# A change to a kernel

A Trainium2 kernel in raw Bass. Each change is traced through the code before it is run; then its result is given, and at the end why.

## The inputs

From the reference program:

~~~python
D_MODEL = 2048
BATCH = 1
SEQ = 512
DEPTH = 1
DEC_BATCH = 8
DEC_SEQ = 4
PAST_LEN = 4096
PAGE_SIZE = 128
HEAD = 128
D_MIX = D_MODEL
D_A = D_MIX // 4
D_B = D_MIX // 4
D_C = D_MIX - D_A - D_B
H_A = D_A // HEAD
DQ_A = HEAD // 2
DV_A = HEAD
H_B = D_B // HEAD
DH_B = HEAD
CMP_BLOCK = 64
N_SEL = 16
WINDOW = 512
H_C = D_C // HEAD
DQK_C = HEAD // 2
DV_C = HEAD
CONV_W = 4
MLSTM_CHUNK = 64
Q_BLOCK = 128
EPS = 1e-6
IN_WIDTHS = (
    H_A * 2 * DQ_A, H_A * 2 * DQ_A, D_A, D_A,
    D_B, 6 * DH_B, 3 * H_B, D_B,
    2 * H_C * DQK_C, D_C, 2 * H_C, D_C, D_C,
)
N_IN = sum(IN_WIDTHS)
kernel_name = 'hybrid_diffattn_nsa_mlstm_step'
_drawn_inputs = setup_inputs
def setup_inputs(seed: int = 0) -> dict:
    key = jax.random.key(seed)
    ks = jax.random.split(key, 32)
    n_pages = PAST_LEN // PAGE_SIZE
    used = DEC_BATCH * n_pages
    n_pool = used + max(1, used // 4)
    win_buf = min(WINDOW, PAST_LEN)
    nrm = jax.random.normal
    inp = {}
    inp['x_prompt'] = nrm(ks[0], (BATCH, SEQ, D_MODEL), jnp.float32)
    inp['x_sample'] = nrm(ks[1], (DEC_BATCH, DEC_SEQ, D_MODEL), jnp.float32)
    inp['cache_a_kv'] = nrm(ks[2], (DEPTH, n_pool, PAGE_SIZE, 2, H_A, HEAD), jnp.float32)
    inp['cache_b_kv'] = nrm(ks[3], (DEPTH, n_pool, PAGE_SIZE, 4, DH_B), jnp.float32)
    inp['state_b_win'] = nrm(ks[4], (DEPTH, DEC_BATCH, win_buf, 2, DH_B), jnp.float32)
    inp['state_c_conv'] = nrm(ks[5], (DEPTH, DEC_BATCH, CONV_W - 1, 2 * H_C * DQK_C), jnp.float32)
    inp['state_c_C'] = 0.1 * nrm(ks[6], (DEPTH, DEC_BATCH, H_C, DV_C, DQK_C), jnp.float32)
    inp['state_c_n'] = 0.1 * nrm(ks[7], (DEPTH, DEC_BATCH, H_C, DQK_C), jnp.float32)
    inp['state_c_m'] = nrm(ks[8], (DEPTH, DEC_BATCH, H_C), jnp.float32)
    perm = jax.random.permutation(ks[9], n_pool)
    inp['page_table'] = perm[:used].reshape(DEC_BATCH, n_pages).astype(jnp.int32)
    inp['norm_g'] = 1.0 + 0.02 * nrm(ks[10], (DEPTH, D_MODEL), jnp.float32)
    inp['w_in'] = nrm(ks[11], (DEPTH, D_MODEL, N_IN), jnp.float32) * D_MODEL ** -0.5
    inp['w_out'] = nrm(ks[12], (DEPTH, D_MIX, D_MODEL), jnp.float32) * D_MIX ** -0.5
    inp['a_qk_g'] = 1.0 + 0.02 * nrm(ks[13], (DEPTH, 2, DQ_A), jnp.float32)
    inp['a_lambda'] = 0.1 * nrm(ks[14], (DEPTH, 4, DQ_A), jnp.float32)
    inp['a_out_g'] = 1.0 + 0.02 * nrm(ks[15], (DEPTH, DV_A), jnp.float32)
    inp['b_qk_g'] = 1.0 + 0.02 * nrm(ks[16], (DEPTH, 4, DH_B), jnp.float32)
    inp['b_cmp_w'] = (1.0 + 0.1 * nrm(ks[17], (DEPTH, 2, CMP_BLOCK), jnp.float32)) / CMP_BLOCK
    inp['c_conv_w'] = nrm(ks[18], (DEPTH, CONV_W, 2 * H_C * DQK_C), jnp.float32) * CONV_W ** -0.5
    inp['c_conv_b'] = 0.02 * nrm(ks[19], (DEPTH, 2 * H_C * DQK_C), jnp.float32)
    gate_noise = 0.1 * nrm(ks[20], (DEPTH, 2, H_C), jnp.float32)
    inp['c_gate_b'] = gate_noise + jnp.array([0.0, 3.0], jnp.float32)[None, :, None]
    inp['c_out_g'] = 1.0 + 0.02 * nrm(ks[21], (DEPTH, DV_C), jnp.float32)
    return inp
def setup_inputs(seed=0):
    import zlib
    import numpy as np
    out = dict(_drawn_inputs(seed))
    spreads = {}
    factors = {'cache_b_kv': 6.674,
     'a_qk_g': 3.63,
     'a_out_g': 8.0,
     'b_qk_g': 4.117,
     'b_cmp_w': 8.0,
     'c_out_g': 8.0}
    for name, (base, spread) in spreads.items():
        noise = np.random.default_rng([zlib.crc32(name.encode()), seed]).standard_normal(out[name].shape)
        drawn = base * np.exp(spread * noise) if base else spread * noise
        out[name] = __import__('jax').numpy.asarray(drawn.astype(out[name].dtype))
    for name, factor in factors.items():
        out[name] = (out[name] * factor).astype(out[name].dtype)
    return out
~~~

## The kernel

This version passes the check below. Parts that the changes do not touch are left out, as marked.

~~~python
from contextlib import ExitStack
import concourse.bass as bass
from concourse import mybir
F32 = mybir.dt.float32
I32 = mybir.dt.int32
F32R = mybir.dt.float32r
ACT = mybir.ActivationFunctionType
ALU = mybir.AluOpType
AX_X = mybir.AxisListType.X
P = 128
D = 2048
KC = D // P
SEQ = 512
DB, DT = 8, 4
NS = DB * DT
ROWS = SEQ + NS
PT = SEQ // P
TILES = [(P * t, P) for t in range(PT)] + [(SEQ, NS)]
N_IN = 7964
HEAD = 128
HA, HB, HC = 4, 4, 8
# ... lines 22 to 27 left out
WIN = 512
# ... lines 29 to 38 left out
C_BG, C_CIF, C_CQK, C_CV = 2816, 2828, 2844, 3868
C_AZ, C_Z = 4892, [6428, 7452]
T_AQ, T_AK, T_AV, T_BQ, T_KC = 0, 512, 1024, 1536, 2048
T_VC, T_KS, T_VS, T_KW, T_VW = 2176, 2304, 2432, 2560, 2688
TW = 2816
# ... lines 44 to 47 left out
class Stage:
# ... lines 49 to 65 left out
    def sems(self, name, n):
        return [self.sem(f"{name}{i}") for i in range(n)]
# ... lines 68 to 74 left out
class Projection:
    PC, RING, NP = 2, 4, KC // 2
    SLOTS = len(SLABS) * NP
    def __init__(self, nc, d, k, s):
        self.nc, self.d, self.k = nc, d, k
        PC, RING = self.PC, self.RING
# ... lines 81 to 91 left out
        self.w_loaded = s.sems("w_loaded", RING)
# ... lines 93 to 97 left out
        self.pages_loaded = s.sems("pages_loaded", 2)
        self.pages_used = s.sem("pages_used")
        self.pooled_out = s.sem("pooled_out")
        self.product_ready = s.sems("product_ready", 3)
        self.evacuated = s.sems("evacuated", 5)
        self.stored = s.sems("stored", 5)
# ... lines 104 to 112 left out
    def stores(j):
        return sum(1 for x in range(j) if x not in CO)
# ... lines 115 to 118 left out
        return sum(n for _, n in SLABS[j])
# ... lines 120 to 131 left out
        _, ids = self.nc.values_load_multi_w_load_instructions(
            self.table[0:1, 4 * q:4 * q + 4], engines=[mybir.EngineType.SP],
            min_val=0, max_val=self.d.cache_b.shape[0] - 1)
# ... lines 135 to 137 left out
    def store(self, sp, j):
        n, at = self.width(j), sum(self.width(x) for x in range(j))
        for t, (r0, rows) in enumerate(TILES[:PT]):
            sp.wait_ge(self.evacuated[t], j + 1)
            sp.dma_start(self.d.proj[r0:r0 + rows, at:at + n], self.out[:, t, 0:n]).then_inc(self.stored[t], 16)
        sp.wait_ge(self.evacuated[4], j + 1)
        for i in range(4):
            sp.dma_start(self.d.proj[SEQ:ROWS, at + n // 4 * i:at + n // 4 * (i + 1)],
                         self.out4[NS * i:NS * i + NS, 0:n // 4]).then_inc(self.stored[4], 16)
# ... lines 147 to 159 left out
    def sp_end(self, sp):
        self.store(sp, len(SLABS) - 1)
        for t in range(5):
            sp.wait_ge(self.stored[t], (16 if t < PT else 64) * self.stores(len(SLABS)))
# ... lines 164 to 177 left out
    def act_slot(self, act, g):
# ... lines 179 to 184 left out
        if j >= AZ:
            for t in range(5):
# ... lines 187 to 190 left out
                else:
                    self.wait_product(act, j, t)
                    act.wait_ge(self.stored[t], (16 if t < PT else 64) * self.stores(j))
# ... lines 194 to 196 left out
        for t in (1, 3):
# ... lines 198 to 201 left out
            if j:
                act.wait_ge(self.stored[t], 16 * j)
# ... lines 204 to 213 left out
    def dve_slot(self, dve, g):
# ... lines 215 to 235 left out
        for t in (0, 2):
            dve.wait_ge(self.product_ready[t], j + 1)
            if j:
                dve.wait_ge(self.stored[t], 16 * j)
# ... lines 240 to 242 left out
        if j:
            dve.wait_ge(self.stored[4], 64 * j)
# ... lines 245 to 304 left out
class Norms:
    BEGIN = 51
    def __init__(self, nc, d, k, host, x, sq, s):
        self.d, self.k, self.host, self.sq = d, k, host, sq
        flat = x[:].rearrange("p t n -> p (t n)")
        self.rows = [flat[:, TW * i:TW * i + TW] for i in range(3)]
# ... lines 311 to 319 left out
        self.tile_loaded = s.sems("n_tile_loaded", 5)
# ... lines 321 to 330 left out
        self.normed = s.sem("n_normed")
        self.stored = s.sems("n_stored", 5)
        self.win_stored = s.sem("n_win_stored")
    def heads(self, t):
        rows = TILES[t][1]
        T = self.rows[t % 3]
        v = lambda c0, n, w: T[0:rows, c0:c0 + n * w].rearrange("p (h w) -> p h w", w=w)
# ... lines 338 to 396 stand in the diff
            act.activation(self.exps[:], self.dots[:], ACT.Exp).then_inc(self.exped, 1)
        t, late = divmod(g - self.BEGIN, 2)
        if not 0 <= t < 5:
            return
        rows = TILES[t][1]
        if late:
# ... lines 403 to 406 left out
        act.wait_ge(self.tile_loaded[t], 16)
# ... lines 408 to 410 left out
        for v, _, _ in self.heads(t):
# ... lines 412 to 415 left out
    def dve(self, dve, g, step):
        ss, k = self.ss, self.k
        if g == self.BEGIN - 3:
# ... lines 419 to 424 left out
        if g == self.BEGIN - 1:
# ... lines 426 to 428 left out
        t, late = divmod(g - self.BEGIN - 2, 2)
        if 0 <= t < 5 and late == 0:
            rows = TILES[t][1]
# ... lines 432 to 438 left out
        t, late = divmod(g - self.BEGIN - 1, 2)
# ... lines 440 to 447 left out
def project(nc, d, k, a, end):
    with Stage(nc, "px") as s:
# ... lines 450 to 457 left out
        x_loaded = s.sems("x_loaded", 5)
# ... lines 459 to 466 left out
        norms = Norms(nc, d, k, a, x, sq, s)
        parts = [(t, q) for t in range(5) for q in range(4)]
        tp = [a.ps[4 + i][:, :].rearrange("p (c r) -> p c r", c=4) for i in range(4)]
        def load_x(eng, t):
            r0, rows = TILES[t]
            if t < PT:
                eng.dma_start(x[:, t, :], d.x_prompt[r0:r0 + rows, :]).then_inc(x_loaded[t], 16)
# ... lines 474 to 476 left out
        with nc.Block() as block:
            @block.sync
            def _(sp):
# ... lines 480 to 491 left out
                a.load_pages(sp, 0)
# ... lines 493 to 500 stand in the diff
                pool.wait_ge(made, 1)
# ... lines 502 to 506 left out
                norms.pool_begin(pool)
# ... lines 508 to 513 left out
                for n, (t, q) in enumerate(parts):
# ... lines 515 to 518 left out
                norms.pool(pool)
            @block.scalar
            def _(act):
                load_x(act, 1)
                load_x(act, 3)
                for n, (t, q) in enumerate(parts):
# ... lines 525 to 595 left out
class Blocks:
    def __init__(self, nc, d, k, s):
# ... lines 598 to 621 left out
        self.g_loaded = s.sem("b_g_loaded")
# ... lines 623 to 627 left out
        self.normed = s.sem("b_normed")
# ... lines 629 to 652 left out
        self.p_stored = s.sems("b_p_stored", 2)
    def pool(self, pool):
        d = self.d
        pool.dma_start(self.g[:], d.b_qk_g[1, :].partition_broadcast(NBLK)).then_inc(self.g_loaded, 16)
# ... lines 657 to 663 left out
        for h in range(1 - HB, HB):
            pool.affine_select(out=self.same[:], in_=self.same[:], compare_op=ALU.not_equal, fill=1.0,
                               base=DT * h, pattern=[[-1, P]], channel_multiplier=1).then_inc(self.masks_ready, 1)
# ... lines 667 to 682 left out
    def pe(self, pe):
# ... lines 684 to 689 left out
        for _ in range(4):
            yield
        pe.wait_ge(self.normed, 1)
# ... lines 693 to 710 left out
        for _ in range(3):
# ... lines 712 to 766 left out
        for _ in range(5):
# ... lines 768 to 780 left out
    def dve(self, dve):
# ... lines 782 to 785 left out
        rows = lambda x0, n: k.attT[:, x0:x0 + n, SEQ:ROWS]
# ... lines 787 to 800 left out
        dve.wait_ge(self.g_loaded, 16)
# ... lines 802 to 809 left out
        dve.tensor_tensor(self.kc[:], self.kc[:], self.g[:].unsqueeze(1).broadcast_to([NBLK, DB + 1, HEAD]),
                          ALU.mult).then_inc(self.normed, 1)
# ... lines 812 to 874 left out
def prompt_attend(nc, d, k):
    units = []
    for t in range(PT):
        for h in range(HA):
# ... lines 879 to 882 left out
    for u, (t, sec, _, _, p0, vcol) in enumerate(units):
        if sec == 0 and p0 == 0:
            continue
        head = (u % 16) // 2 if sec == 0 else (u % 16) % 4
# ... lines 887 to 895 stand in the diff
        w = s.sb("w", [P, 2, 512])
# ... lines 897 to 903 left out
        po = [s.ps(f"po{i}", [P, 4, HEAD]) for i in range(2)]
        blocks = Blocks(nc, d, k, s)
        row_banks = (blocks.cx, blocks.cy)
        made = s.sem("made")
        rows_loaded = s.sems("rows_loaded", 5)
        row_turned = s.sem("row_turned")
        row_copied = s.sem("row_copied")
        scored = s.sem("scored")
        maxed = s.sem("maxed")
# ... lines 913 to 921 left out
        stored = s.sems("stored", 2)
        NA = [sum(1 for v in pvs[:i] if v[2] == 0) for i in range(NV + 1)]
        def tile(t):
            return k.rows_p[:, t, :] if t < PT else k.rows_s[:, :]
        with nc.Block() as block:
            @block.sync
# ... lines 928 to 934 stand in the diff
                    sp.dma_start(d.o_att[P * t:P * t + P, 512 * sec:512 * sec + 512],
                                 o[:, c % 2, :]).then_inc(stored[c % 2], 16)
                for b in range(2):
                    sp.wait_ge(stored[b], 8 * NSEC)
# ... lines 939 to 946 left out
            @block.tensor
# ... lines 948 to 955 stand in the diff
                        for c in range(4 * q, min(4 * q + 4, XCH)):
# ... lines 957 to 1015 left out
            def _(act):
# ... lines 1017 to 1025 left out
                def copy_rows(t):
                    r0, rows = TILES[t]
# ... lines 1028 to 1047 left out
            def _(dve):
# ... lines 1049 to 1077 left out
                def finish(i):
# ... lines 1079 to 1081 left out
                    if c >= 2:
                        dve.wait_ge(stored[c % 2], 16 * (c // 2))
# ... lines 1084 to 1112 left out
def decode_attend(nc, d, k):
    NG, RING = PAGES // 4, 4
# ... lines 1115 to 1119 left out
    NA, NB_ = NG + 1, NG + 3
    NC = NA + NB_
# ... lines 1122 to 1128 left out
    a_of = {n: a for a, n in enumerate(a_steps)}
    with Stage(nc, "da") as s:
# ... lines 1131 to 1134 left out
        kT = s.sb("kT", [P, 2, HA + 1, 512])
# ... lines 1136 to 1139 left out
        pT = s.sb("pT", [P, 2, 4, HA, 8])
# ... lines 1141 to 1155 left out
        late = s.sb("late", [8, DB * NS + 8])
        both = s.sb("both", [P, 4 * HA])
# ... lines 1158 to 1161 left out
        oo = s.sb("oo", [4 * HA, 3, DB, HEAD])
        tp = [s.ps(f"tp{i}", [P, 4, P]) for i in range(2)]
        sa = [s.ps(f"sa{i}", [P, 512]) for i in range(2)]
        sbp = s.ps("sb", [P, 512])
        pt = s.ps("pt", [P, 4, P])
# ... lines 1167 to 1173 stand in the diff
        spread = s.sem("spread")
        dve_step = s.sem("dve_step")
# ... lines 1176 to 1204 left out
        stored = s.sem("stored")
        def a_col(what, p):
            return p if what == "page" else NG
        with nc.Block() as block:
            @block.sync
            def _(sp):
                sp.dma_start(table[:], d.page_table.rearrange("(a b) n -> a (b n)", a=1)).then_inc(table_loaded, 16)
                sp.wait_ge(table_loaded, 16)
                for n, (b, what, p) in enumerate(steps):
                    if what == "page":
# ... lines 1215 to 1218 left out
                        if m >= RING:
                            old = next(x for x in range(N) if steps[x][1] == "page"
                                       and steps[x][0] * NG + steps[x][2] == m - RING)
# ... lines 1222 to 1230 stand in the diff
                        sp.dma_start(pw[:, b % 2, :, :], d.b_win[b, :, :].rearrange(
                            "(i p) n -> p i n", p=P)).then_inc(win_loaded[b % 2], 16)
                place = d.o_att[SEQ:ROWS, :].rearrange("(b t) n -> t b n", t=DT)
                sp.wait_ge(out_act, 3)
                sp.wait_ge(out_dve, 3)
                for x in range(3):
                    for h in range(HA):
                        c = 512 * x + HEAD * h
                        sp.dma_start(place[:, :, c:c + HEAD], oo[4 * h:4 * h + 4, x, :, :]).then_inc(stored, 16)
                sp.wait_ge(stored, 16 * 3 * HA)
            @block.gpsimd
            def _(pool):
                for v in (hot, late, late_w, both, four):
# ... lines 1244 to 1253 left out
                v = late[0:4, 0:DB * NS].rearrange("p (b n) -> p b n", b=DB)
# ... lines 1255 to 1259 left out
                v = late[0:4, DB * NS:DB * NS + 4]
                pool.affine_select(out=v, in_=v, compare_op=ALU.is_gt, fill=NEG, base=0,
                                   pattern=[[1, 4]], channel_multiplier=-1).then_inc(made, 1)
                v = late[:, DB * NS + 4:DB * NS + 5]
# ... lines 1264 to 1266 left out
                for c in range(2):
                    pool.affine_select(out=v, in_=v, compare_op=ALU.not_equal, fill=1.0, base=-4 * c,
                                       pattern=[[-32, HA], [-1, 4]], channel_multiplier=1).then_inc(made, 1)
# ... lines 1270 to 1275 left out
            def _(pe):
                def turn(n, x):
# ... lines 1278 to 1286 stand in the diff
                        m, i = turns[at - 2]
                        before = sum(1 for _, y in turns[:at - 1] if y % 2 == i % 2)
                        pe.wait_ge(act_copied if i % 2 == 0 else dve_copied, before)
                    for c in range(4):
                        src = (pw[:, b % 2, c, 0:HEAD] if what == "win" else
                               pa[:, (b * NG + p) % RING, c, HEAD * j:HEAD * j + HEAD] if j < HA else
# ... lines 1293 to 1295 left out
                def score(n):
# ... lines 1297 to 1299 left out
                    if what != "win":
# ... lines 1301 to 1303 left out
                        for h in range(HA):
                            out, keys = (sa[a % 2][32 * h:32 * h + 32, :], kT[:, n % 2, h, :]) if what == "page" else \
# ... lines 1306 to 1310 left out
                    for i in range(4):
                        if what == "new":
                            for x in range(2):
                                last = pe.matmul(sbp[32 * i:32 * i + 32, NS * x:NS * x + NS], k.qb[:, b, :],
                                                 k.keys_s[:, HA + x, :], start=True, stop=True)
                        else:
                            last = pe.matmul(sbp[32 * i:32 * i + 32, 0:P], k.qb[:, b, :],
                                             kT[:, n % 2, HA, P * i:P * i + P], start=True, stop=True)
                    last.then_inc(scored_b, 1)
                def turn_p(n):
                    b, what, p = steps[n]
                    if what != "win":
# ... lines 1323 to 1325 left out
                        if what == "page":
# ... lines 1327 to 1479 left out
            def _(dve):
# ... lines 1481 to 1538 left out
                def finish(b, part):
# ... lines 1540 to 1560 left out
                    elif part in (2, 3):
                        c0, c1 = ((0, NA), (S0, NC))[part - 2]
# ... lines 1563 to 1566 left out
                    else:
                        c0, c1 = groups[part - 4]
# ... lines 1569 to 1615 left out
def hosted(nc, host, first, last, guest):
    def beats(part, g):
        for _ in range(4 if g % host.NP < host.NP - 1 else 0):
            next(part, None)
    with nc.Block() as block:
        @block.sync
        def _(sp):
            part = guest.sp(sp)
            for g in range(first, last):
                host.sp_slot(sp, g)
                beats(part, g)
            for _ in part:
                pass
            if last == host.SLOTS:
                host.sp_end(sp)
        @block.gpsimd
        def _(pool):
            for _ in guest.pool(pool):
                pass
        @block.scalar
        def _(act):
            part = guest.act(act)
            for g in range(first, last):
                host.act_slot(act, g)
                beats(part, g)
            for _ in part:
                pass
        @block.vector
        def _(dve):
            part = guest.dve(dve)
            for g in range(first, last):
                host.dve_slot(dve, g)
                beats(part, g)
            for _ in part:
                pass
        @block.tensor
        def _(pe):
            part = guest.pe(pe)
            for g in range(first, last):
                host.pe_slot(pe, g, part)
            for _ in part:
                pass
class Convolve:
# ... lines 1659 to 1661 left out
    def __init__(self, nc, d, k, host, s):
        self.d, self.k, self.host = d, k, host
# ... lines 1664 to 1669 left out
        self.xs = s.sb("xs", [P, 8, DB, DT + 3])
        self.sig = s.sb("sig", [P, 2, ROWS])
        self.gin = s.sb("gin", [P, 5, 2 * HC])
# ... lines 1673 to 1675 left out
        self.x_loaded = s.sems("x_loaded", 3)
        self.w_loaded = s.sem("w_loaded")
        self.g_loaded = s.sem("g_loaded")
# ... lines 1679 to 1691 left out
        self.stored = s.sem("stored")
    def tp(self, n):
        return self.banks[n % 2][:, :].rearrange("p (c r) -> p c r", c=4)
    def sp(self, sp):
        d, CQ = self.d, C_CQK
        def load_x(t):
            r0, rows = TILES[t]
            if t >= 3:
                sp.wait_ge(self.turned, 4 + 2 * (t - 2))
            sp.dma_start(self.x[0:rows, t % 3, :], d.proj[r0:r0 + rows, CQ:CQ + QKC]).then_inc(self.x_loaded[t % 3], 16)
        sp.dma_start(self.old[32:36, :], d.c_conv_w).then_inc(self.w_loaded, 16)
        sp.dma_start(self.old[36:37, :], d.c_conv_b.unsqueeze(0)).then_inc(self.w_loaded, 16)
# ... lines 1704 to 1730 stand in the diff
        return iter(())
    def pe(self, pe):
        k = self.k
        for n, (what, t, h) in enumerate(self.JOBS):
# ... lines 1735 to 1739 left out
            elif what == "old":
                src, rows = self.old, 3 * DB
            else:
                pe.wait_ge(self.x_loaded[t % 3], 16 * (t // 3 + 1))
                src, rows = self.x[:, t % 3, :], TILES[t][1]
# ... lines 1745 to 1753 left out
        pe.wait_ge(self.g_loaded, 96)
        for a in range(2):
            pe.wait_ge(self.copied, self.N - 1 + a)
            for t in range(PT):
                last = pe.transpose(self.banks[a][0:HC, P * t:P * t + P], self.gin[:, t, HC * a:HC * a + HC], k.ident[:])
            last.then_inc(self.g_turned, 1)
            yield
        for a in range(2):
            last = pe.transpose(self.banks[2][0:HC, NS * a:NS * a + NS], self.gin[0:NS, 4, HC * a:HC * a + HC],
# ... lines 1763 to 1765 left out
        for _ in range(self.TAPS + 4 + 2):
            yield
        for t, (r0, rows) in enumerate(TILES):
# ... lines 1769 to 1779 left out
        for _ in range(self.START + self.N - 4 + 3):
# ... lines 1781 to 1785 left out
        for _ in range(self.TAPS):
# ... lines 1787 to 1793 left out
    def dve(self, dve):
# ... lines 1795 to 1797 left out
        for n, (what, t, h) in enumerate(self.JOBS):
# ... lines 1799 to 1826 left out
        for x in range(32):
# ... lines 1828 to 1830 left out
            outs = ((k.qkT[:, c, 0:SEQ], self.xp[:, c, j:j + SEQ]),
                    (k.qkT[:, c, SEQ:ROWS].rearrange("p (b t) -> p b t", b=DB), self.xs[:, c, :, j:j + DT]))
# ... lines 1833 to 1851 left out
        for t, (r0, rows) in enumerate(TILES):
# ... lines 1853 to 1856 left out
        dve.wait_ge(self.k_copied, 5)
# ... lines 1858 to 1866 stand in the diff
        self.ones = s.sb("ones8", [HC, P])
# ... lines 1868 to 1887 left out
        self.v_loaded = s.sems("v_loaded", 2)
# ... lines 1889 to 1920 left out
    def sp(self, sp):
        d, V = self.d, self.V
# ... lines 1923 to 1928 stand in the diff
            yield
        for u, (c, hf) in enumerate(self.UNITS):
            for _ in range(self.UNITBEATS):
                yield
            sp.wait_ge(self.h_ready, u + 1)
            sp.dma_start(d.h_c[P * c:P * c + P, 512 * hf:512 * hf + 512],
                         self.h_out[:].rearrange("p h n -> p (h n)")).then_inc(self.h_stored, 16)
            if hf and c + 2 < PT:
                load_v(c + 2)
        yield
        sp.wait_ge(self.fin, 1)
        for x in range(4):
            sp.dma_start(d.C_p[2 * x:2 * x + 2].rearrange("y v n -> v y n"),
                         self.w[:, x, :].rearrange("p (y n) -> p y n", y=2)).then_inc(self.out_stored, 16)
        for y in range(2):
            sp.dma_start(d.n_p[y:HC:2, :].rearrange("x n -> n x").unsqueeze(2),
                         self.S[DC * y:DC * y + DC, :, HEAD:V],
                         allow_slow_non_contiguous=True).then_inc(self.out_stored, 16)
        sp.dma_start(d.m_p.unsqueeze(1), self.m[:]).then_inc(self.out_stored, 16)
        sp.wait_ge(self.out_stored, 16 * 7)
        sp.wait_ge(self.h_stored, 16 * len(self.UNITS))
# ... lines 1950 to 1964 left out
    def pe(self, pe):
        k, V = self.k, self.V
        for _ in range(3):
# ... lines 1968 to 1970 left out
        for c in range(PT):
# ... lines 1972 to 1974 left out
            for x in range(3):
# ... lines 1976 to 1981 stand in the diff
        pe.wait_ge(self.w_exped, 1)
# ... lines 1983 to 1989 left out
        for u, (c, hf) in enumerate(self.UNITS):
# ... lines 1991 to 2022 left out
            for x in range(4):
                h = 4 * hf + x
                rows = slice(DC * (h % 2), DC * (h % 2) + DC)
                out = (self.bx, self.by)[x % 2][:, V * (x // 2):V * (x // 2) + V]
# ... lines 2027 to 2034 stand in the diff
            last = pe.transpose(self.bx[:, P * x:P * x + P], self.S[:, x, 0:HEAD], k.ident[:])
        last.then_inc(self.turned, 1)
        yield
    def act(self, act):
        for _ in range(3):
            yield
        small = self.bx[:, 0:3 * HC].rearrange("p (x h) -> p x h", x=3)
        for c in range(PT):
            act.wait_ge(self.r_turned, c + 1)
            act.activation(self.col[:, c, 0, :], small[:, 0, :], ACT.Copy)
            act.activation(self.col[:, c, 1:3, :], small[:, 1:3, :], ACT.Exp).then_inc(self.r_copied, 1)
# ... lines 2046 to 2051 stand in the diff
        for u, (c, hf) in enumerate(self.UNITS):
            act.wait_ge(self.scored, u + 1)
# ... lines 2054 to 2059 left out
            for _ in range(self.UNITBEATS):
                yield
    def dve(self, dve):
# ... lines 2063 to 2100 left out
        for c in range(PT):
            if c + 1 < PT:
                rows(c + 1)
            else:
                dve.wait_ge(self.cs_exped, 1)
# ... lines 2106 to 2111 stand in the diff
                              ALU.mult).then_inc(self.q_scaled, 1)
            if x == 0:
# ... lines 2114 to 2123 left out
        for u, (c, hf) in enumerate(self.UNITS):
# ... lines 2125 to 2153 left out
                              ALU.add).then_inc(self.state_ready, 1)
            if u + 1 < len(self.UNITS):
# ... lines 2156 to 2162 stand in the diff
    V = HEAD + 1
    START = 8
    def __init__(self, nc, d, k, host, s):
        self.d, self.k = d, k
        self.bx, self.by, self.bz = host.ps[5], host.ps[6], host.ps[7]
# ... lines 2168 to 2192 left out
        self.c0 = s.sb("c0", [P, DB, HC, DC])
# ... lines 2194 to 2232 left out
    def sp(self, sp):
        d = self.d
        sp.dma_start(self.m[:], d.c_m.rearrange("b h -> h b"), allow_slow_non_contiguous=True).then_inc(self.st_loaded, 16)
        sp.dma_start(self.n0[:], d.c_n.rearrange("b (x y) n -> (b x) (y n)", y=2)).then_inc(self.st_loaded, 16)
        sp.dma_start(self.n0b[:], d.c_n).then_inc(self.st_loaded, 16)
        for i in range(DB):
            sp.dma_start(self.c0[:, i, :, :], d.c_C[i].rearrange("h v n -> v h n")).then_inc(self.st_loaded, 16)
        new = d.proj[SEQ:ROWS, C_CV:C_CV + HC * HEAD].rearrange("r (x y n) -> r x y n", x=4, y=2)
        sp.dma_start(self.v[:], d.proj[SEQ:ROWS, C_CV:C_CV + HC * HEAD].rearrange("r (h n) -> r h n", h=HC)
                     ).then_inc(self.v_loaded, 16)
        for x in range(4):
            sp.dma_start(self.vq[NS * x:NS * x + NS, :, 0:HEAD], new[:, x, :, :]).then_inc(self.v_loaded, 16)
        for _ in range(self.START + 19):
            yield
        sp.wait_ge(self.h_ready, 2)
        for x in range(4):
            sp.dma_start(d.h_c[SEQ:ROWS, 2 * HEAD * x:2 * HEAD * x + 2 * HEAD],
                         self.h_out[NS * x:NS * x + NS, :, :].rearrange("p y n -> p (y n)")).then_inc(self.h_stored, 16)
        for _ in range(HC + 2):
            yield
        sp.wait_ge(self.fin, 1)
        for i in range(DB):
            sp.dma_start(d.C_s[i].rearrange("h v n -> v h n"), self.c0[:, i, :, :]).then_inc(self.out_stored, 16)
        sp.dma_start(d.n_s, self.n0b[:]).then_inc(self.out_stored, 16)
        sp.dma_start(d.m_s, self.bh[:, 1, :]).then_inc(self.out_stored, 16)
        sp.wait_ge(self.out_stored, 16 * (DB + 2))
        sp.wait_ge(self.h_stored, 64)
    def pool(self, pool):
# ... lines 2261 to 2278 left out
        pool.affine_select(out=batch, in_=batch, compare_op=ALU.is_ge, fill=NEG, base=0,
                           pattern=[[-DT, 32], [0, DT]], channel_multiplier=1).then_inc(self.made, 1)
        pool.wait_ge(self.made, 10)
        pool.affine_select(out=self.blk[:], in_=self.blk[:], compare_op=ALU.is_ge, fill=0.0, base=0,
                           pattern=[[-DT, DB]], channel_multiplier=1).then_inc(self.made, 1)
        pool.wait_ge(self.made, 11)
        pool.affine_select(out=self.blk[:], in_=self.blk[:], compare_op=ALU.is_ge, fill=0.0, base=DT - 1,
                           pattern=[[DT, DB]], channel_multiplier=-1).then_inc(self.made, 1)
# ... lines 2287 to 2289 left out
        for _ in range(self.START):
# ... lines 2291 to 2360 left out
        for _ in range(self.START):
# ... lines 2362 to 2365 left out
        for _ in range(DB):
# ... lines 2367 to 2378 left out
    def dve(self, dve):
# ... lines 2380 to 2382 left out
        for _ in range(self.START - 4):
# ... lines 2384 to 2386 left out
        for i in range(DB):
            r = slice(DT * i, DT * i + DT)
            dve.tensor_tensor_scan(self.b[:, r], self.ones[:, 0:DT], k.gates_s[:, 1, r], 0.0, ALU.mult, ALU.add).then_inc(
# ... lines 2390 to 2477 left out
def output(nc, d, k):
# ... lines 2479 to 2482 left out
    RING, AHEAD = 4, 2
    TURN = [PT, 0, 1, 2, 3]
    LAST = len(TURN) - 1
    Q = SLAB // 4
    with Stage(nc, "ou") as s:
# ... lines 2488 to 2509 left out
        hc_loaded = s.sems("hc_loaded", 2)
        att_loaded = s.sems("att_loaded", 2)
        zab_loaded = s.sems("zab_loaded", 2)
        zc_loaded = s.sems("zc_loaded", 2)
        w_loaded = s.sems("w_loaded", RING)
        x_loaded = s.sems("x_loaded", 5)
# ... lines 2516 to 2530 left out
        product_ready = s.sems("product_ready", 3)
        y_ready = s.sems("y_ready", 5)
        stored = s.sems("stored", 5)
# ... lines 2534 to 2539 left out
        with nc.Block() as block:
            @block.sync
            def _(sp):
                def load_tile(u):
                    r0, rows = TILES[TURN[u]]
# ... lines 2545 to 2547 left out
                    sp.dma_start(hc[0:rows, i, :], d.h_c[r0:r0 + rows, :]).then_inc(hc_loaded[i], 16)
                    sp.dma_start(att[0:rows, i, :], d.o_att[r0:r0 + rows, :]).then_inc(att_loaded[i], 16)
                    sp.dma_start(zab[0:rows, i, :], d.proj[r0:r0 + rows, C_AZ:C_AZ + 1024]).then_inc(zab_loaded[i], 16)
                    for x in range(2):
                        sp.dma_start(zc[0:rows, i, 512 * x:512 * x + 512],
                                     d.proj[r0:r0 + rows, C_Z[x]:C_Z[x] + 512]).then_inc(zc_loaded[i], 16)
# ... lines 2554 to 2559 left out
                def load_x(j, t):
                    r0, rows = TILES[t]
                    if j:
                        sp.wait_ge(stored[t], 16 * j)
                    sp.dma_start(out[:, t, :], d.x_prompt[r0:r0 + rows, SLAB * j:SLAB * j + SLAB]).then_inc(x_loaded[t], 16)
                def store(j, t):
                    r0, rows = TILES[t]
                    sp.wait_ge(y_ready[t], j + 1)
                    if t < PT:
                        sp.dma_start(d.y_p[r0:r0 + rows, SLAB * j:SLAB * j + SLAB], out[:, t, :]).then_inc(stored[t], 16)
                        return
                    for i in range(4):
                        sp.dma_start(d.y_s[:, SLAB * j + Q * i:SLAB * j + Q * i + Q],
                                     out4[NS * i:NS * i + NS, j, :]).then_inc(stored[t], 16)
# ... lines 2574 to 2604 left out
                for t in range(5):
                    sp.wait_ge(stored[t], (16 if t < PT else 64) * NSL)
# ... lines 2607 to 2625 left out
            def _(act):
                def norms(u):
# ... lines 2628 to 2630 left out
                    for h in range(HC):
                        act.activation(sq[0:rows, HA + h, :], hc[0:rows, i, HEAD * h:HEAD * h + HEAD], ACT.Square,
                                       accum_out=ss[0:rows, t, HA + h:HA + h + 1]).then_inc(squared, 1)
# ... lines 2634 to 2637 left out
                    act.wait_ge(squared, (HA + HC) * (u + 1))
# ... lines 2639 to 2832 left out
def stages(nc, d, k, s):
    k.eps = s.sb("eps", [P, 1])
    with Stage(nc, "mx") as m:
# ... lines 2836 to 2838 left out
        k.pkv = m.sb("pkv", [P, DB, HEAD])
# ... lines 2840 to 2846 stand in the diff
                k.gates_s = c.sb("gates_s", [HC, 2, NS])
                with Stage(nc, "mi") as m2:
                    k.qkT = m2.sb("qkT", [P, 8, ROWS])
                    k.k_rows = m2.sb("k_rows", [P, 5, HC * DC])
# ... lines 2851 to 2861 stand in the diff
            k.rows_s = a.sb("rows_s", [NS, TW])
            k.qa = a.sb("qa", [P, DB, HA, 32])
            k.qb = a.sb("qb", [P, DB, 32])
            k.keys_s = a.sb("keys_s", [P, HA + 2, NS])
            k.selb = a.sb("selb", [P, DB, PAGES // 4, 2])
            with Stage(nc, "ap") as p:
                k.attT = p.sb("attT", [P, XCH, ROWS])
                k.rows_p = p.sb("rows_p", [P, PT, TW])
# ... lines 2870 to 2878 left out
OUTPUTS = [(1, SEQ, D), (DB, DT, D), (1, 1, SEQ, 2, HA, HEAD), (1, DB, DT, 2, HA, HEAD),
           (1, 1, SEQ, 4, HEAD), (1, DB, DT, 4, HEAD), (1, 1, WIN, 2, HEAD), (1, DB, WIN, 2, HEAD),
           (1, 1, 3, QKC), (1, DB, 3, QKC), (1, 1, HC, HEAD, DC), (1, DB, HC, HEAD, DC),
           (1, 1, HC, DC), (1, DB, HC, DC), (1, 1, HC), (1, DB, HC)]
def build(nc, a, o):
# ... lines 2884 to 2888 left out
    d.b_win = a["state_b_win"][0].rearrange("b w a d -> b w (a d)")
# ... lines 2890 to 2901 left out
    d.win_p = o[6][0, 0].rearrange("t a d -> t (a d)")
    d.win_s = o[7][0].rearrange("b t a d -> b t (a d)")
# ... lines 2904 to 2906 left out
    d.proj = nc.dram_tensor("proj", [ROWS, N_IN], F32).ap()
    d.normed = nc.dram_tensor("normed", [ROWS, TW], F32).ap()
# ... lines 2909 to 2927 left out
~~~

## The check

Each version is built for the chip and then run in the instruction-level simulator with its race detector on. The run must end, and the outputs must be finite and agree with the reference within bounds. A version can fail by a data race, a semaphore race, a deadlock, NaN or inf, wrong values, a read of memory that it has not written, or a refusal by the build. The simulator fills memory that was never written with NaN and refuses most reads of bytes that still belong to an earlier tile.

## Change 1, to the kernel above

~~~diff
--- before.py
+++ after.py
@@ -338,59 +338,49 @@
         return [(v(T_AQ, 8, DC), 0, self.ga[0:rows, 0, :]), (v(T_AK, 8, DC), 8, self.ga[0:rows, 1, :]),
                 (v(T_BQ, HB, HEAD), 16, self.gb[0:rows, 0, :]), (v(T_KS, 1, HEAD), 20, self.gb[0:rows, 2, :]),
                 (v(T_KW, 1, HEAD), 21, self.gb[0:rows, 3, :])]
-    def load(self, sp, t):
+    def load(self, pool, t):
         r0, rows = TILES[t]
-        sp.dma_start(self.rows[t % 3][0:rows, :], self.d.proj[r0:r0 + rows, 0:TW]).then_inc(self.tile_loaded[t], 16)
+        pool.wait_ge(self.host.stored[t], (16 if t < PT else 64) * 6)
+        pool.dma_start(self.rows[t % 3][0:rows, :], self.d.proj[r0:r0 + rows, 0:TW]).then_inc(self.tile_loaded[t], 16)
     def stores(self, t):
         return (4 if t < PT else 3 + DB) * 16
-    def store(self, sp, t):
+    def store(self, pool, t):
         d, (r0, rows), T = self.d, TILES[t], self.rows[t % 3]
-        sp.wait_ge(self.normed, t + 1)
+        pool.wait_ge(self.normed, t + 1)
         a, b, q0 = (d.a_kv_p, d.b_kv_p, r0) if t < PT else (d.a_kv_s, d.b_kv_s, 0)
-        sp.dma_start(d.normed[r0:r0 + rows, :], T[0:rows, :]).then_inc(self.stored[t], 16)
-        sp.dma_start(a[q0:q0 + rows, :], T[0:rows, T_AK:T_BQ]).then_inc(self.stored[t], 16)
-        sp.dma_start(b[q0:q0 + rows, :], T[0:rows, T_KC:T_KW]).then_inc(self.stored[t], 16)
+        pool.dma_start(d.normed[r0:r0 + rows, :], T[0:rows, :]).then_inc(self.stored[t], 16)
+        pool.dma_start(a[q0:q0 + rows, :], T[0:rows, T_AK:T_BQ]).then_inc(self.stored[t], 16)
+        pool.dma_start(b[q0:q0 + rows, :], T[0:rows, T_KC:T_KW]).then_inc(self.stored[t], 16)
         if t < PT:
-            sp.dma_start(d.win_p[q0:q0 + rows, :], T[0:rows, T_KW:TW]).then_inc(self.stored[t], 16)
+            pool.dma_start(d.win_p[q0:q0 + rows, :], T[0:rows, T_KW:TW]).then_inc(self.stored[t], 16)
             return
         for b in range(DB):
-            sp.dma_start(d.win_s[b, WIN - DT:WIN, :], T[DT * b:DT * b + DT, T_KW:TW]).then_inc(self.stored[t], 16)
-    def sp(self, sp, g):
-        d, host = self.d, self.host
-        if g == self.BEGIN - 1:
-            for t in range(5):
-                sp.wait_ge(host.stored[t], (16 if t < PT else 64) * 6)
-                if t < 3:
-                    self.load(sp, t)
-        t, late = divmod(g - self.BEGIN - 4, 2)
-        if 0 <= t < 5 and late == 0:
-            self.store(sp, t)
-        elif 0 <= t < 2:
-            sp.wait_ge(self.stored[t], self.stores(t))
-            self.load(sp, t + 3)
-        if 24 <= g < 32:
-            b = g - 24
-            sp.dma_start(d.win_s[b, 0:WIN - DT, :], d.b_win[b, DT:WIN, :]).then_inc(self.win_stored, 16)
-    def sp_end(self, sp):
-        for t in range(5):
-            if self.BEGIN + 2 * t + 4 >= 64:
-                self.store(sp, t)
-        for t in range(5):
-            sp.wait_ge(self.stored[t], self.stores(t))
-        sp.wait_ge(self.win_stored, 16 * DB)
+            pool.dma_start(d.win_s[b, WIN - DT:WIN, :], T[DT * b:DT * b + DT, T_KW:TW]).then_inc(self.stored[t], 16)
     def pool_begin(self, pool):
         d = self.d
         pool.dma_start(self.ga[:], d.a_qk_g.partition_broadcast(P)).then_inc(self.gains_loaded, 16)
         pool.dma_start(self.gb[:], d.b_qk_g.partition_broadcast(P)).then_inc(self.gains_loaded, 16)
         pool.dma_start(self.lp[:], d.a_lambda.partition_broadcast(P)).then_inc(self.lambda_loaded, 16)
     def pool(self, pool):
+        d = self.d
         pool.wait_ge(self.gains_ready, 2)
+        for t in range(3):
+            self.load(pool, t)
         for t, (_, rows) in enumerate(TILES):
             pool.wait_ge(self.scaled, t + 1)
             for v, _, g in self.heads(t):
                 n, w = v.shape[1], v.shape[2]
                 last = pool.tensor_tensor(v, v, g.unsqueeze(1).broadcast_to([rows, n, w]), ALU.mult)
             last.then_inc(self.normed, 1)
+            self.store(pool, t)
+            if t + 3 < 5:
+                pool.wait_ge(self.stored[t], self.stores(t))
+                self.load(pool, t + 3)
+        for b in range(DB):
+            pool.dma_start(d.win_s[b, 0:WIN - DT, :], d.b_win[b, DT:WIN, :]).then_inc(self.win_stored, 16)
+        for t in range(5):
+            pool.wait_ge(self.stored[t], self.stores(t))
+        pool.wait_ge(self.win_stored, 16 * DB)
     def act(self, act, g):
         if g == self.BEGIN - 2:
             act.wait_ge(self.dotted, 1)
@@ -493,8 +483,6 @@
                 a.load_pages(sp, 1)
                 for g in range(end):
                     a.sp_slot(sp, g)
-                    norms.sp(sp, g)
-                norms.sp_end(sp)
             @block.gpsimd
             def _(pool):
                 pool.memset(k.ident[:], 0.0).then_inc(made, 1)
@@ -887,9 +875,9 @@
         pvs.append((u, t, sec, head, vcol))
     NU, NV = len(units), len(pvs)
     NSEC = 3 * PT
-    TURN_AT = {0: (0, 4), 2: (1,), 5: (2,), 8: (3,)}
+    TURN_AT = {0: (0,), 3: (1,), 8: (2,), 12: (3,), 15: (4,)}
     TURNS = [t for i in sorted(TURN_AT) for t in TURN_AT[i]]
-    GUEST_FROM = 9
+    GUEST_FROM = 18
     NQ = -(-XCH // 4)
     with Stage(nc, "pa") as s:
         e = s.sb("e", [P, 6, 512])
@@ -928,7 +916,8 @@
             def _(sp):
                 for t in TURNS:
                     r0, rows = TILES[t]
-                    sp.dma_start(tile(t)[0:rows, :], d.normed[r0:r0 + rows, :]).then_inc(rows_loaded[t], 16)
+                    for c0, c1 in ((0, T_BQ), (T_BQ, TW)):
+                        sp.dma_start(tile(t)[0:rows, c0:c1], d.normed[r0:r0 + rows, c0:c1]).then_inc(rows_loaded[t], 16)
                 for c in range(NSEC):
                     t, sec = c // 3, c % 3
                     sp.wait_ge(finished, c + 1)
@@ -948,8 +937,9 @@
             def _(pe):
                 def turn_rows(t):
                     rows = TILES[t][1]
-                    pe.wait_ge(rows_loaded[t], 16)
                     for q in range(NQ):
+                        if q % 2 == 0:
+                            pe.wait_ge(rows_loaded[t], 16 + 8 * q)
                         n = NQ * TURNS.index(t) + q
                         if n >= 2:
                             pe.wait_ge(row_copied, n - 1)
@@ -1167,7 +1157,8 @@
         ptb = s.ps("ptb", [P, 512])
         po = s.ps("po", [P, 512])
         table_loaded = s.sem("table_loaded")
-        loaded = s.sems("loaded", RING)
+        a_loaded = s.sems("a_loaded", RING)
+        b_loaded = s.sems("b_loaded", RING)
         win_loaded = s.sems("win_loaded", 2)
         zeroed = s.sem("zeroed")
         made = s.sem("made")
@@ -1222,9 +1213,10 @@
                             sp.wait_ge(summed, old + 1)
                         for i in range(4):
                             sp.dma_start(pa[:, m % RING, i, :], d.cache_a[bass.ds(pages[i], 1), :, :]
-                                         .rearrange("a p n -> p (a n)")).then_inc(loaded[m % RING], 16)
+                                         .rearrange("a p n -> p (a n)")).then_inc(a_loaded[m % RING], 16)
+                        for i in range(4):
                             sp.dma_start(pb[:, m % RING, i, :], d.cache_b[bass.ds(pages[i], 1), :, 256:512]
-                                         .rearrange("a p n -> p (a n)")).then_inc(loaded[m % RING], 16)
+                                         .rearrange("a p n -> p (a n)")).then_inc(b_loaded[m % RING], 16)
                     elif what == "win":
                         if b >= 2:
                             sp.wait_ge(summed, n - 2 * G + 1)
@@ -1278,9 +1270,9 @@
                     b, what, p = steps[n]
                     j = jobs[n][x]
                     at = first_turn[n] + x
-                    if x == 0 and what == "page":
+                    if what == "page" and j in (0, HA):
                         m = b * NG + p
-                        pe.wait_ge(loaded[m % RING], 128 * (m // RING + 1))
+                        pe.wait_ge((b_loaded if j else a_loaded)[m % RING], 64 * (m // RING + 1))
                     if x == 0 and what == "win":
                         pe.wait_ge(win_loaded[b % 2], 16 * (b // 2 + 1))
                     if at >= 2:
@@ -1704,27 +1696,28 @@
         sp.dma_start(self.old[0:3 * DB, :], d.c_conv.rearrange("b t n -> (b t) n")).then_inc(self.w_loaded, 16)
         sp.dma_start(self.gbias[:], d.c_gate_b.rearrange("a h -> h a"),
                      allow_slow_non_contiguous=True).then_inc(self.g_loaded, 16)
+        for t, (r0, rows) in enumerate(TILES):
+            sp.wait_ge(self.host.stored[t], (16 if t < PT else 64) * 6)
+            sp.dma_start(self.gin[0:rows, t, :], d.proj[r0:r0 + rows, C_CIF:C_CIF + 2 * HC]).then_inc(self.g_loaded, 16)
         for _ in range(12):
             yield
         for t in range(5):
-            sp.wait_ge(self.host.stored[t], (16 if t < PT else 64) * 10)
+            sp.wait_ge(self.host.stored[t], (16 if t < PT else 64) * 8)
         load_x(0)
         load_x(1)
         load_x(2)
-        for t, (r0, rows) in enumerate(TILES):
-            sp.dma_start(self.gin[0:rows, t, :], d.proj[r0:r0 + rows, C_CIF:C_CIF + 2 * HC]).then_inc(self.g_loaded, 16)
         sp.dma_start(d.conv_p, d.proj[SEQ - 3:SEQ, CQ:CQ + QKC]).then_inc(self.stored, 16)
         for b in range(DB):
             r = SEQ + DT * b
             sp.dma_start(d.conv_s[b], d.proj[r + 1:r + DT, CQ:CQ + QKC]).then_inc(self.stored, 16)
-        for _ in range(8):
+        for _ in range(self.START - 12 + 2):
             yield
         for t in range(3, 5):
             load_x(t)
             yield
             yield
         sp.wait_ge(self.stored, 16 * (DB + 1))
-    EARLY, START, TAPS = 3, 20, 24
+    EARLY, START, TAPS = 3, 24, 24
     def pause(self, n):
         return self.EARLY if n == 0 else self.START - self.EARLY - 4 if n == 4 else 0
     def pool(self, pool):
@@ -1858,9 +1851,9 @@
 class PromptMemory:
     V = HEAD + 1
     UNITS = [(c, hf) for c in range(PT) for hf in range(2)]
-    HEADBEATS, UNITBEATS = 11, 5
+    HEADBEATS, UNITBEATS = 15, 7
     def __init__(self, nc, d, k, host, s):
-        self.d, self.k = d, k
+        self.d, self.k, self.host = d, k, host
         self.bx, self.by, self.bz = host.ps[5], host.ps[6], host.ps[7]
         V = self.V
         self.v = s.sb("v", [P, 2, HC, V])
@@ -1923,6 +1916,8 @@
         def load_v(c):
             sp.dma_start(self.v[:, c % 2, :, 0:HEAD], d.proj[P * c:P * c + P, C_CV:C_CV + HC * HEAD].rearrange(
                 "r (h n) -> r h n", h=HC)).then_inc(self.v_loaded[c % 2], 16)
+        for t in range(5):
+            sp.wait_ge(self.host.stored[t], (16 if t < PT else 64) * 10)
         load_v(0)
         load_v(1)
         for _ in range(self.HEADBEATS):
@@ -1976,6 +1971,7 @@
                 last = pe.transpose(small[:, x, :], self.row[:, c, x, :], k.ident[0:HC, 0:HC])
             last.then_inc(self.r_turned, 1)
             yield
+            yield
         pe.wait_ge(self.diag_ready, 1)
         pe.matmul(self.bz[:, 0:PT * HC], self.ones[:], self.diag[:].rearrange("p c h -> p (c h)"),
                   start=True, stop=True).then_inc(self.cs_spread, 1)
@@ -2027,8 +2023,8 @@
                 pe.matmul(out, self.qs_of(h, c), self.S[rows, h // 2, :], start=True, stop=False)
                 last = pe.matmul(out, self.w[:, x, :], self.v[:, c % 2, h, :], start=False, stop=True)
             last.then_inc(self.summed, 1)
-            yield
-            yield
+            for _ in range(self.UNITBEATS - 3):
+                yield
         pe.wait_ge(self.state_ready, len(self.UNITS))
         pe.wait_ge(self.h_ready, len(self.UNITS))
         for x in range(4):
@@ -2046,6 +2042,7 @@
             if c == PT - 1:
                 act.activation(self.win[:], self.win[:], ACT.Exp).then_inc(self.w_exped, 1)
                 act.activation(self.cs[:], self.cs[:], ACT.Exp).then_inc(self.cs_exped, 1)
+            yield
             yield
         for x in range(4):
             yield
@@ -2106,6 +2103,7 @@
                 dve.tensor_tensor(self.diag[:], k.ident[0:HC, 0:HC].unsqueeze(1).broadcast_to([HC, PT, HC]),
                                   self.cs[:].unsqueeze(2).broadcast_to([HC, PT, HC]), ALU.mult).then_inc(self.diag_ready, 1)
             yield
+            yield
         for x in range(4):
             dve.wait_ge(self.q_spread, x + 1)
             dve.tensor_tensor(self.qs[:, x, :], k.qkT[:, x, 0:SEQ], (self.bx, self.by)[x % 2][:],
@@ -2156,7 +2154,8 @@
                 block_rows(u + 1)
             if hf and c + 2 < PT:
                 key_weights(c + 2)
-            yield
+            for _ in range(self.UNITBEATS - 4):
+                yield
         dve.wait_ge(self.turned, 1)
         dve.tensor_copy(self.w[:], self.bx[:].rearrange("p (x n) -> p x n", x=4)).then_inc(self.fin, 1)
 class SampleMemory:
@@ -2840,7 +2839,7 @@
         k.neglam = m.sb("neglam", [P, 1])
         with Stage(nc, "pj") as s:
             host = Projection(nc, d, k, s)
-            project(nc, d, k, host, 80)
+            project(nc, d, k, host, 64)
             with Stage(nc, "ml") as c:
                 k.qkT_s = c.sb("qkT_s", [P, 8, NS])
                 k.k_rows_s = c.sb("k_rows_s", [NS, HC * DC])
@@ -2851,11 +2850,11 @@
                     k.gate_i = m2.sb("gate_i", [HC, ROWS])
                     k.gate_f = m2.sb("gate_f", [HC, ROWS])
                     with Stage(nc, "cv") as g:
-                        hosted(nc, host, 80, 100, Convolve(nc, d, k, host, g))
+                        hosted(nc, host, 64, 88, Convolve(nc, d, k, host, g))
                     with Stage(nc, "mp") as g:
-                        hosted(nc, host, 100, 116, PromptMemory(nc, d, k, host, g))
+                        hosted(nc, host, 88, 112, PromptMemory(nc, d, k, host, g))
                 with Stage(nc, "md") as g:
-                    hosted(nc, host, 116, 128, SampleMemory(nc, d, k, host, g))
+                    hosted(nc, host, 112, 128, SampleMemory(nc, d, k, host, g))
         with Stage(nc, "at") as a:
             k.ones = a.sb("ones", [P, P])
             k.causal = a.sb("causal", [P, P])
~~~

### Trace

1. The hunks, in order.
- Norms: `load`, `store` and the final waits move from SP to the gpsimd queue. It touches `rows[t % 3]`, `tile_loaded`, `normed`, `stored`, `win_stored`, `host.stored`, `d.normed`, `d.win_s`.
- project: `norms.sp` and `norms.sp_end` go.
- prompt_attend: `TURN_AT` and `GUEST_FROM` change. Each row tile loads as two DMAs, both on `rows_loaded[t]`, and `turn_rows` waits `16 + 8 * q` for even q.
- decode_attend: `loaded` splits into `a_loaded` and `b_loaded`, with waits of 64 per round.
- Convolve: `gin` loads move to the front behind six stores, the conv wait goes from 10 to 8 stores, and START goes from 20 to 24.
- PromptMemory: beats become 15 and 7, a wait for ten stores is added, and extra yields appear.
- stages: the splits become 64, 88, 112, 128.

2. Norms on gpsimd, DMA legality. The DMAs move F32 with no transpose and no PSUM, so gpsimd may issue them. For t=0 the load waits `host.stored[0]` at 96, as SP did. For t=4 it waits 64*6 = 384. Can a later slab's increments meet the 96 early? The evacuation of slab j waits `stored[t], 16 * j`, so store j+1 cannot be issued before store j has landed. Closed by that line.

3. Norms deadlock. Pool loads tiles 0, 1, 2, then for t=0 waits `scaled` 1, multiplies, stores, waits `stored[0]` at 64, and loads tile 3. ACT takes tile t at g = 51 + 2t, so tile 3 at 57. DVE reaches late == 0 for t=0 at g = 53. Tile 3 therefore depends on DVE work at about slot 53 and ACT work at 51 and 52, all earlier on those queues. Tile 4 (slot 59) depends on `stored[1]`, hence on about slot 55. The last tile's DVE work is at g = 61 and ACT's late half at 60, both below `end` = 64. No cycle shows.

4. Norms overwrite. `self.load(pool, t + 3)` overwrites `rows[t % 3]` after `pool.wait_ge(self.stored[t], self.stores(t))`: four stores for t < 4 give 64, and all four DMAs use that semaphore, so the full count means all landed. Tile 4 has 3 + 8 = 11 stores, 176, as `stores(4)` says. `store` waits `normed`, so its DMAs follow the multiplies. `win_stored` receives 8 increments of 16 and is waited at 128. The end waits moved with the stores, so `d.normed` is complete before the Block ends.

5. Convolve on SP. The first `next` at g=64 waits six stores, which earlier slots have already demanded for Norms. Five `gin` DMAs plus `gbias` total 96, and PE waits `g_loaded, 96`. After 12 yields the thirteenth `next` falls at slot 67 (four beats per slot), three slots into slab 8. Is store 7 issued by SP by then? The old code at slot 83 waited for ten stores, with store 9 at the same offset within its slab. `sp_slot`'s lines are left out, but the offset within the slab is equal, so its issue point does not move relative to the wait. Columns 2844 to 3868 against eight slabs: the SLABS line is left out. At 512 per slab eight reach 4096, six reach 3072 (gates end at 2844), and ten reach 5120 (C_CV ends at 4892).

6. Convolve's later loads. SP does 14 more yields, so `load_x(3)` is at `next` 27 and waits `turned` 6. PE's matching job comes near START + 2 = 26 beats, and PE needs weights from earlier SP slots. `x_loaded[t % 3]` takes its second increment after `turned`, so each wait has one source. No cycle is visible.

7. PromptMemory beats. PE's head is 3 + 4 × 2 + 4 = 15 against HEADBEATS 15; the old was 3 + 4 + 4 = 11. The unit's added yields are UNITBEATS − 3 = 4 on PE (old 2) and UNITBEATS − 4 = 3 on DVE (old 1), a rise of two each, like UNITBEATS. `self.host` is stored in `__init__` before `sp` uses it. Slots 88 to 111 give 84 beats for 15 + 56 = 71. `C_CV` is read after ten stores, and store 9 is due in slab 10, before slot 88. Consistent.

8. decode_attend. Page m puts four 16s on `a_loaded[m % 4]` and four on `b_loaded[m % 4]`. m=0 waits 64, m=4 waits 128, and the refill waits `summed` of the older page. Every wait is for a full round, and the next round on that slot is gated by `summed, old + 1`. PE waits `a_loaded` at j = 0 and `b_loaded` at j = HA, before the transposes that read `pa` and `pb`. Closed. The `jobs` table is left out.

9. prompt_attend turns. Tile 1 is turned at loop step 3, tile 2 at 8, tile 3 at 12, tile 4 at 15, and the guest starts at 18. The unit list is only partly printed; `u % 16` suggests sixteen or more units per query tile, so each is likely early enough. NQ = ceil(XCH / 4), with XCH left out. Turned sections of 4 + 4 + 4 + KS + KW would give 14, so NQ = 4 and the even q are 0 and 2, with waits 16 and 32. The total is 32, so no starvation under that count.

10. What meets the wait of 16? SP issues, for each t:
`for c0, c1 in ((0, T_BQ), (T_BQ, TW)):` with `.then_inc(rows_loaded[t], 16)`.
The second DMA is issued directly after the first, with no wait between. Both are on the same semaphore, and PE does `pe.wait_ge(rows_loaded[t], 16 + 8 * q)`, which for q=0 is 16. PE then transposes columns the first DMA writes. Does queue order separate them? The Trainium skill's page on DMA says completion is not FIFO per issuing engine, that up to sixteen SDMA engines each post +1 on their own, and that two in-flight DMAs sharing one semaphore let a wait for the first pass early on the second's increments.

11. Concrete trip for t=0, 128 rows, k=16. Fifteen engines finish the first DMA and one of them also finishes its part of the second: the count is 16, while eight partitions of columns 0 to 1535 are still missing. Alternatively the second DMA finishes whole before the first. Tile 4 has 32 rows and allows the same mix.

12. Is there another guard before PE's read at q=0? The printed lines show only that wait, plus `row_copied` for n >= 2, which orders banks and not loads. In the old code one DMA per tile and one wait of 16 made the increment unique. The wait of 32 at q=2 is sound, but comes after q = 0 and 1 have read. The suspicion stands: different increments can meet the wait of 16.

13. Weighing. The Norms move, the slot splits and the decode semaphores close on the printed lines. The one fault is `rows_loaded[t]` with two unordered DMAs and an intermediate wait. A race detector meets it at the first row tile of prompt_attend, as a wait that increments of either DMA can satisfy. The unprotected SBUF read is its consequence, so a data race report ranks second. The forecast is a semaphore race.

Verdict before the run: it fails with a semaphore race (chance of passing: 14 in 100).

### Result

The version failed with a semaphore race.

~~~text
SemaphoreRace: PE (I-12072) waits for semaphore $136 pa_rows_loaded0 >= 16, which can be met by SP (I-11973) (incremented it to 16) and also by SP (I-11974) (incremented it to 32): on hardware the wait may pass after either.
~~~

## Trying a fix

Steps 10 to 12 found this fault. `PE (I-12072)` is the wait of 16 at q = 0 on `pa_rows_loaded0`; `SP (I-11973)` and `SP (I-11974)` are the two column loads of tile 0. Each load needs its own semaphore and wait.

~~~diff
--- before.py
+++ after.py
@@ -895,4 +895,5 @@
         made = s.sem("made")
         rows_loaded = s.sems("rows_loaded", 5)
+        rest_loaded = s.sems("rest_loaded", 5)
         row_turned = s.sem("row_turned")
         row_copied = s.sem("row_copied")
@@ -917,6 +918,6 @@
                 for t in TURNS:
                     r0, rows = TILES[t]
-                    for c0, c1 in ((0, T_BQ), (T_BQ, TW)):
-                        sp.dma_start(tile(t)[0:rows, c0:c1], d.normed[r0:r0 + rows, c0:c1]).then_inc(rows_loaded[t], 16)
+                    for c0, c1, loaded in ((0, T_BQ, rows_loaded), (T_BQ, TW, rest_loaded)):
+                        sp.dma_start(tile(t)[0:rows, c0:c1], d.normed[r0:r0 + rows, c0:c1]).then_inc(loaded[t], 16)
                 for c in range(NSEC):
                     t, sec = c // 3, c % 3
@@ -940,5 +941,5 @@
                     for q in range(NQ):
                         if q % 2 == 0:
-                            pe.wait_ge(rows_loaded[t], 16 + 8 * q)
+                            pe.wait_ge((rest_loaded if q else rows_loaded)[t], 16)
                         n = NQ * TURNS.index(t) + q
                         if n >= 2:
~~~

Each semaphore now receives one DMA's 16, so each wait has one source. Columns below `T_BQ` are covered at q = 0 and the rest at q = 2, likely matching the left-out chunk order with four groups. Five more semaphores must fit. The main risk is a fault hidden behind this one in the retimed guests or the split page loads, whose printed waits count full rounds. Chance of passing: 83 in 100.

The patched version passed the check.

The run confirms that separate semaphores cure the race; the patched version was not run on a chip. The patch adds no order beyond what each half needs, keeps the early start on the first columns, and gives up only five more semaphores. The forecast's "likely" on the chunk order and four groups was a guess at left-out lines. The retimed guests and split page loads were never run without the other hunks, so neither is proven alone.

## Why change 1 failed

The deciding rule is in the Trainium skill's page on DMA: when two DMAs in flight share one semaphore, an early wait can pass on a mixture of their increments, so a partial count does not say which bytes have landed.

In the kernel before the change, one DMA per row tile made 16 the full count.

By that page a chip would be harmed: PE could transpose columns not yet loaded (not run).

The trace in hindsight. The forecast of a semaphore race was right, by the true cause: step 10 decided it, with step 12 and the fifteen-plus-one trip of step 11.

One false statement, step 11: "the second DMA finishes whole before the first". Both halves have the same row count and queue, so they use the same engines. The DMA page says each semaphore write lands only after every earlier write from that engine, so all sixteen second-half increments imply that the count is 32 and the first half has landed.

Steps 5 to 9 leaned on left-out lines: SLABS, the job lists, some PE yields and XCH. The patched version passing the check settles those doubts for the simulator only. The trace named no second fault, and the run showed none.

To carry over. When one load is split into several DMAs so that a consumer can start on the first part, check that no later part's increment can meet the wait for the first part. A semaphore for each part gives that, and so does issuing the later part only after the first part's full count has arrived.
